# A change to a kernel

A Trainium2 kernel in Tile. Each change is traced through the code before it is run; then its result is given, and at the end why.

## The inputs

From the reference program:

~~~python
D_MODEL = 1024
BATCH = 1
SEQ = 512
DEPTH = 2
HEAD_DIM = 64
MOBA_HEADS = D_MODEL // (2 * HEAD_DIM)
MOBA_BLOCK = 256
MOBA_TOPK = 3
NSA_HEADS = D_MODEL // (2 * HEAD_DIM)
NSA_KV_GROUPS = 2
NSA_HEADS_PER_GROUP = NSA_HEADS // NSA_KV_GROUPS
NSA_CMP_BLOCK = 32
NSA_CMP_STRIDE = 16
NSA_CMP_HIDDEN = 256
NSA_SLC_BLOCK = 64
NSA_TOPN = 16
NSA_WINDOW = 512
NSA_FORCE_SCORE = 1e6
FOX_HEADS = D_MODEL // HEAD_DIM
D_FF = 4 * D_MODEL
REL_BUCKETS = 32
REL_MAX_DISTANCE = 1024
QUERY_BLOCK = 128
SEQ_ALIGN = MOBA_BLOCK
RMS_EPS = 1e-5
NEG_INF = -1e30
MOBA_W = MOBA_HEADS * HEAD_DIM
NSA_W = NSA_HEADS * HEAD_DIM
NSA_KV_W = NSA_KV_GROUPS * HEAD_DIM
EVEN_SPLITS = (MOBA_W, MOBA_W, MOBA_W, NSA_W) + (NSA_KV_W,) * 6 + (3 * NSA_HEADS,)
EVEN_IN = sum(EVEN_SPLITS)
FOX_W = FOX_HEADS * HEAD_DIM
ODD_SPLITS = (FOX_W, FOX_W, FOX_W, FOX_HEADS)
ODD_IN = sum(ODD_SPLITS)
N_BIAS_HEADS = MOBA_HEADS + NSA_HEADS
kernel_name = 'moba_nsa_fox_hybrid_trunk'
def setup_inputs(seed: int = 0) -> dict:
    key = jax.random.key(seed)
    ks = jax.random.split(key, 20)
    f32 = jnp.float32
    def nrm(k, shape, scale):
        return jax.random.normal(k, shape, f32) * scale
    n_even = (DEPTH + 1) // 2
    n_odd = DEPTH // 2
    cmp_in = NSA_CMP_BLOCK * HEAD_DIM
    return {
        'x': nrm(ks[0], (BATCH, SEQ, D_MODEL), 1.0),
        'rel_bias': nrm(ks[1], (REL_BUCKETS, N_BIAS_HEADS), 0.5),
        'mix_norm': 1.0 + nrm(ks[2], (DEPTH, D_MODEL), 0.02),
        'mlp_norm': 1.0 + nrm(ks[3], (DEPTH, D_MODEL), 0.02),
        'even_w_in': nrm(ks[4], (n_even, D_MODEL, EVEN_IN), D_MODEL ** -0.5),
        'even_w_out': nrm(ks[5], (n_even, MOBA_W + NSA_W, D_MODEL), (MOBA_W + NSA_W) ** -0.5),
        'cmp_pos_k': nrm(ks[6], (n_even, NSA_CMP_BLOCK, HEAD_DIM), 0.2),
        'cmp_pos_v': nrm(ks[7], (n_even, NSA_CMP_BLOCK, HEAD_DIM), 0.2),
        'cmp_k_w1': nrm(ks[8], (n_even, cmp_in, NSA_CMP_HIDDEN), cmp_in ** -0.5),
        'cmp_k_w2': nrm(ks[9], (n_even, NSA_CMP_HIDDEN, HEAD_DIM), NSA_CMP_HIDDEN ** -0.5),
        'cmp_v_w1': nrm(ks[10], (n_even, cmp_in, NSA_CMP_HIDDEN), cmp_in ** -0.5),
        'cmp_v_w2': nrm(ks[11], (n_even, NSA_CMP_HIDDEN, HEAD_DIM), NSA_CMP_HIDDEN ** -0.5),
        'odd_w_in': nrm(ks[12], (n_odd, D_MODEL, ODD_IN), D_MODEL ** -0.5),
        'odd_b_forget': 3.0 + nrm(ks[13], (n_odd, FOX_HEADS), 0.5),
        'odd_w_out': nrm(ks[14], (n_odd, FOX_W, D_MODEL), FOX_W ** -0.5),
        'mlp_w1': nrm(ks[15], (DEPTH, D_MODEL, D_FF), D_MODEL ** -0.5),
        'mlp_w2': nrm(ks[16], (DEPTH, D_FF, D_MODEL), D_FF ** -0.5),
        'final_norm': 1.0 + nrm(ks[17], (D_MODEL,), 0.02),
    }
def setup_inputs(seed=0):
    import zlib
    import numpy as np
    out = dict(_drawn_inputs(seed))
    spreads = {}
    factors = {'mix_norm': 5.896, 'cmp_pos_k': 8.0, 'final_norm': 2.875}
    for name, (base, spread) in spreads.items():
        noise = np.random.default_rng([zlib.crc32(name.encode()), seed]).standard_normal(out[name].shape)
        drawn = base * np.exp(spread * noise) if base else spread * noise
        out[name] = __import__('jax').numpy.asarray(drawn.astype(out[name].dtype))
    for name, factor in factors.items():
        out[name] = (out[name] * factor).astype(out[name].dtype)
    return out
~~~

## The kernel

This version passes the check below. Parts that the changes do not touch are left out, as marked.

~~~python
from contextlib import ExitStack
import concourse.bass as bass
import concourse.tile as tile
from concourse import mybir
from concourse.masks import make_identity
F32 = mybir.dt.float32
FR = mybir.dt.float32r
I32 = mybir.dt.int32
AF = mybir.ActivationFunctionType
ALU = mybir.AluOpType
AX = mybir.AxisListType
P = 128
S = 512
D = 1024
NT = S // P
KD = D // P
FF = 4096
HD = 64
NEG = -1e30
SCALE = HD ** -0.5
RMS_EPS = 1e-5
RSQRT_BITS = 0x5F3759DF - (1 << 22) - (1 << 31)
SEG = [0, 128, 384, 768]
PTW = 1280
BANKS = [(0, [(0, 0)]), (512, [(1, 0), (3, 384)]), (1024, [(2, 0)])]
PTOFF = {0: 0, 1: 512, 3: 896, 2: 1024}
BUCKET_START = list(range(16)) + [16, 21, 27, 35, 46, 59, 77, 99, 128, 166, 216, 280, 363, 470]
W_RAW = 1024
MIX0_LOW = "PDPDDPDDDDDPDPDDDPDPDPDPPPDDDPPPDPDPDPPDDDDDDPDDDDPDPPPPDDDPPDPDD"
FOX_LOW = "DDPDDDPPPDPDPDDDDPPDPDDDPDPDPDPDD"
MLP_LOW = "D"
MIX0_CMP = "c1 c0 b k h00 h01 h10 h11 q"
MIX0_ORDER = "b c0 k1 q1 n0 v1 v0 k0 n1 m1 c1 m0 k2 n2 o45 o0 n3 k3 m2 m3 o17 o6 o23"
FOX_ORDER = "v0 f k0 k1 k2 k3 p0 v1 k4 p1 p2 o01 k5 v3 v2 p3 k6 p4 p5 p6 k7 o23 o45 p7 o67"
class Trunk:
    def __init__(self, ctx, tc, I, out):
        self.ctx, self.tc, self.nc, self.I, self.out = ctx, tc, tc.nc, I, out
        self.n = 0
        self.pieces = 0
        self.phase = "D"
        e = ctx.enter_context
        PS = bass.MemoryType.PSUM
        self.const = e(tc.tile_pool(name="const", bufs=1))
        self.sm = e(tc.tile_pool(name="sm", bufs=8))
        self.vh = e(tc.tile_pool(name="vh", bufs=4))
        self.xtp = e(tc.tile_pool(name="xtp", bufs=1))
        self.raw = e(tc.tile_pool(name="raw", bufs=5))
        self.whl = e(tc.tile_pool(name="whl", bufs=3))
        self.ps = e(tc.tile_pool(name="ps", bufs=2, space=PS))
        self.dr = e(tc.tile_pool(name="dr", bufs=1, space=bass.MemoryType.DRAM))
        self.ident = self.const.tile([P, P], F32, name="ident")
        make_identity(self.nc, self.ident)
    def nm(self, s):
        self.n += 1
        return f"{s}_{self.n}"
    def psum(self, tag):
        return self.ps.tile([P, 512], F32, tag=tag, name=self.nm(tag))
    def split(self, srcs, shape, pool):
        nc = self.nc
        a, b = shape
        n = a * b
        raw = self.raw.tile([P, W_RAW], F32, tag="raw", name=self.nm("raw"))
        rv = raw[:, :n].rearrange("p (a b) -> p a b", a=a)
        for c0, c1, src in srcs:
            nc.sync.dma_start(rv[:, :, c0:c1], src)
        def parts(pin=False):
            hl = (pool or self.whl).tile([P, 2, W_RAW], FR, tag="whl", name=self.nm("whl"))
            i0 = nc.scalar.activation(hl[:, 0, :n], raw[:, :n], AF.Copy)
            eng = nc.gpsimd if self.phase[self.pieces % len(self.phase)] == "P" else nc.vector
            self.pieces += 1
            i1 = eng.tensor_tensor(hl[:, 1, :n], raw[:, :n], hl[:, 0, :n].bitcast(F32), op=ALU.subtract)
            if pin:
                self.tc.keep_in_program_order(i0)
                self.tc.keep_in_program_order(i1)
            hv = hl[:, :, :n].rearrange("p t (a b) -> p t a b", a=a)
            return [(hv[:, 0, i], hv[:, 1, i]) for i in range(a)]
        return parts
    def load_cols(self, w, ranges):
        v = w.rearrange("(k p) c -> p k c", p=P)
# ... lines 80 to 82 left out
        for k0 in range(0, v.shape[1], step):
            k1 = min(k0 + step, v.shape[1])
            srcs, c = [], 0
            for lo, hi in ranges:
                srcs.append((c, c + hi - lo, v[:, k0:k1, lo:hi]))
                c += hi - lo
            calls.append(self.split(srcs, (k1 - k0, n), None))
        return calls
    def cols(self, w, ranges):
        return [pair for call in self.load_cols(w, ranges) for pair in call()]
    def rows(self, w, r0, n, pool=None):
        out = []
        for k in range(n):
            v = w[r0 + k * P:r0 + (k + 1) * P, :].rearrange("(k p) c -> p k c", p=P)
            out += self.split([(0, D, v)], (1, D), pool)()
        return out
    def mm3(self, ps, ahl, bhl, first, last):
        mm = self.nc.tensor.matmul
        mm(ps, ahl[0], bhl[0], start=first, stop=False)
        mm(ps, ahl[0], bhl[1], start=False, stop=False)
        mm(ps, ahl[1], bhl[0], start=False, stop=last)
    def proj_t(self, ps, w, c0, x, halves=False, part=None):
        for a, b in ([part] if part else [(0, 512)]):
            for k in range(KD):
                wk = (w[k][0][:, c0:c0 + P], w[k][1][:, c0:c0 + P])
                xk = (x[0][:, k, a:b], x[1][:, k, a:b])
                self.mm3(ps[:, a:b], wk, xk, k == 0, k == KD - 1)
    def proj_n(self, ps, w, n, x, t):
        for k in range(KD):
            wk = (w[k][0][:, :n], w[k][1][:, :n])
            xk = (x[0][:, k, t * P:(t + 1) * P], x[1][:, k, t * P:(t + 1) * P])
            self.mm3(ps[:, :n], xk, wk, k == 0, k == KD - 1)
    def bcast_row(self, tile_ap, row):
        src = bass.AP(tensor=row.tensor, offset=row.offset, ap=[[0, P], [1, D]])
        self.nc.sync.dma_start(tile_ap, src)
    def inv_rms(self, h, cuts, sq_out):
        nc = self.nc
        st = self.sm.tile([P, 8], F32, tag="nrm", name=self.nm("nrm"))
        m, y, u = (st[:, i:i + 1] for i in range(3))
        sq = [st[:, 3 + i:4 + i] for i in range(len(cuts) - 1)]
        for i, q in enumerate(sq):
            nc.scalar.activation(sq_out(i), h[:, cuts[i]:cuts[i + 1]], AF.Square, accum_out=q)
        ssq = sq[0]
        for q in sq[1:]:
            nc.vector.tensor_tensor(m, ssq, q, op=ALU.add)
            ssq = m
        nc.vector.tensor_scalar(m, ssq, 0.5 / D, 0.5 * RMS_EPS, op0=ALU.mult, op1=ALU.add)
        nc.vector.tensor_scalar(y.bitcast(I32), m.bitcast(I32), 1, None, op0=ALU.logical_shift_right)
        nc.vector.tensor_scalar(y.bitcast(I32), y.bitcast(I32), -1, RSQRT_BITS, op0=ALU.mult, op1=ALU.add)
        for _ in range(3):
            nc.vector.scalar_tensor_tensor(u, y, m, y, op0=ALU.mult, op1=ALU.mult)
            nc.vector.scalar_tensor_tensor(y, u, -1.5, y, op0=ALU.add, op1=ALU.mult)
        return y
    def norm(self, h, dst, g):
        y = self.inv_rms(h, (0, D), lambda i: dst)
        for c in (slice(0, D // 2), slice(D // 2, D)):
            self.nc.vector.scalar_tensor_tensor(dst[:, c], h[:, c], y, g[:, c], op0=ALU.mult, op1=ALU.mult)
    def row_tile(self, row, name):
        g = self.raw.tile([P, W_RAW], F32, tag="raw", name=self.nm(name))[:, :D]
        self.bcast_row(g, row)
        return g
    def norm_t(self, hs, g, after=None, pool=None, plain=False):
        nc = self.nc
        xhi = self.xtp.tile([P, KD, S], FR, tag="xhi", name=self.nm("xhi"))
        xlo = self.xtp.tile([P, KD, S], FR, tag="xlo", name=self.nm("xlo"))
        for t in range(NT):
            if pool is None:
                xn = self.raw.tile([P, W_RAW], F32, tag="raw", name=self.nm("xn"))
            else:
                xn = pool.tile([P, PTW], F32, tag="P", name=self.nm("xn"))[:, :D]
            if plain:
                for c in (slice(0, D // 2), slice(D // 2, D)):
                    nc.vector.tensor_tensor(xn[:, c], hs[t][:, c], g[:, c], op=ALU.mult)
            else:
                self.norm(hs[t], xn, g)
            if t == 0 and after is not None:
                after()
            for j in range(2):
                pt = self.psum("pt")
                for i in range(4):
                    k = 4 * j + i
                    nc.tensor.transpose(pt[:, i * P:(i + 1) * P], xn[:, k * P:(k + 1) * P], self.ident)
                pv = pt.rearrange("p (k c) -> p k c", k=4)
                dh = xhi[:, 4 * j:4 * j + 4, t * P:(t + 1) * P]
                dl = xlo[:, 4 * j:4 * j + 4, t * P:(t + 1) * P]
                self.x_act = nc.scalar.activation(dh, pv, AF.Copy)
                self.x_dve = nc.vector.tensor_tensor(dl, pv, dh.bitcast(F32), op=ALU.subtract)
        return xhi, xlo
    def sub(self, out, ps, hi, scale=None):
        if scale is None:
            self.nc.vector.tensor_tensor(out, ps, hi.bitcast(F32), op=ALU.subtract)
        else:
            self.nc.vector.scalar_tensor_tensor(out, ps, scale, hi.bitcast(F32), op0=ALU.mult, op1=ALU.subtract)
    def round(self, out, src):
        self.nc.gpsimd.tensor_scalar(out, src, 1.0, 1.0, op0=ALU.mult, op1=ALU.mult)
    def softmax(self, passes, band, gate):
        nc = self.nc
        pt = self.pP.tile([P, PTW], F32, tag="P", name=self.nm("P"))
        st = self.sm.tile([P, 3, 4], F32, tag="sst", name=self.nm("sst"))
        for qi in range(NT):
            w = P * (qi + 1)
            ps = self.psum("s")
            for i, (q, k) in enumerate(passes):
                nc.tensor.matmul(ps[:, :w], q[:, qi * P:(qi + 1) * P], k[:, :w],
                                 start=i == 0, stop=i == len(passes) - 1)
            seg = pt[:, SEG[qi]:SEG[qi] + w]
            mn, sm, r = (st[:, a, qi:qi + 1] for a in range(3))
            nc.vector.tensor_tensor_reduce(seg, ps[:, :w], band[:, S - w:S], 1.0, 3e38, ALU.add, ALU.min, mn)
            nc.scalar.activation(seg, seg, AF.Exp, bias=mn, scale=-1.0, accum_out=sm)
            nc.vector.reciprocal(r, sm)
            nc.gpsimd.tensor_scalar(seg, seg, r, 1.0 if gate is None else gate[:, qi:qi + 1], op0=ALU.mult, op1=ALU.mult)
        return pt
    def transpose_p(self, p):
        nc = self.nc
        hi = self.pPT.tile([P, PTW], FR, tag="PTh", name=self.nm("PTh"))
        lo = self.pPT.tile([P, PTW], FR, tag="PTl", name=self.nm("PTl"))
        for off, js in BANKS:
            pt = self.psum("pt")
            w = 0
            for j, c in js:
                for qi in range(j, NT):
                    a = SEG[qi] + j * P
                    b = c + (qi - j) * P
                    nc.tensor.transpose(pt[:, b:b + P], p[:, a:a + P], self.ident)
                    w = max(w, b + P)
            nc.scalar.activation(hi[:, off:off + w], pt[:, :w], AF.Copy)
            nc.vector.tensor_tensor(lo[:, off:off + w], pt[:, :w], hi[:, off:off + w].bitcast(F32), op=ALU.subtract)
        return hi, lo
    def pv(self, po, pt, vs, first, last):
        mm = self.nc.tensor.matmul
        js = [0, 1, 3, 2]
        for i, j in enumerate(js):
            w = S - j * P
            o = PTOFF[j]
            mm(po[:, j * P:], vs[j], pt[0][:, o:o + w], start=first and i == 0, stop=False)
            mm(po[:, j * P:], vs[j], pt[1][:, o:o + w], start=False, stop=last and i == 3)
    def combine(self, po, o, lower):
        a, b = (slice(0, HD), slice(HD, P)) if lower else (slice(HD, P), slice(0, HD))
        self.nc.scalar.activation(o[a], po[b], AF.Copy)
        self.nc.vector.tensor_tensor(o[a], po[a], o[a], op=ALU.add)
    def split_o(self, o):
        hl = self.pO.tile([P, 2, S], FR, tag="O", name=self.nm("O"))
        self.round(hl[:, 0], o)
        self.nc.gpsimd.tensor_tensor(hl[:, 1], o, hl[:, 0].bitcast(F32), op=ALU.subtract)
        return hl
    def out_proj(self, w, pairs, os, hs):
        nc = self.nc
        wc = [self.rows(w, P * i, 1)[0] for i in pairs]
        for t in range(NT):
            for n in range(2):
                ps = self.psum("acc")
                for k, o in enumerate(os):
                    self.mm3(ps, (o[:, 0, t * P:(t + 1) * P], o[:, 1, t * P:(t + 1) * P]),
                             (wc[k][0][:, n * 512:(n + 1) * 512], wc[k][1][:, n * 512:(n + 1) * 512]),
                             k == 0, k == len(os) - 1)
                hv = hs[t][:, n * 512:(n + 1) * 512]
                nc.vector.tensor_tensor(hv, ps, hv, op=ALU.add)
    def band_setup(self, pool):
        nc, I = self.nc, self.I
        rb = self.sm.tile([32, 16], F32, tag="rb", name="rb")
        nc.sync.dma_start(rb, I["rel_bias"])
        tb = self.sm.tile([33, 16], F32, tag="tb", name="tb")
        nc.vector.memset(tb, -NEG)
        nc.vector.tensor_scalar(tb[0:32], rb, -1.0, None, op0=ALU.mult)
        eh = pool.tile([33, 640], F32, name="onehot")
        nc.sync.dma_start(eh, I["bucket_onehot"])
        vb = pool.tile([16, 640], F32, name="vb")
# ... lines 250 to 254 left out
        self.vb = self.dr.tile([16, 640], F32, name="bias_rows")
        nc.sync.dma_start(self.vb, vb)
    def band_rows(self, heads):
        nc, vb = self.nc, self.vb
        for h in heads:
            rep = self.dr.tile([1, P, 640], F32, name=f"bias_dram{h}")
            nc.sync.dma_start(rep, vb[h:h + 1].rearrange("p (o c) -> p o c", o=1).to_broadcast([1, P, 640]))
            self.bias_dram[h] = rep
    def band(self, head):
        b = self.pB.tile([P, S], F32, tag="band", name=self.nm("band"))
        sc = self.bias_dram[head]
        self.nc.sync.dma_start(b, bass.AP(tensor=sc.tensor, offset=sc.offset + 127, ap=[[639, P], [1, S]]))
        return b
    def stack_q(self, ps, r):
        o = slice(HD, P) if r.start == 0 else slice(0, HD)
        qs = self.pQ.tile([P, S], FR, tag="QS", name=self.nm("QS"))
        self.nc.scalar.activation(qs[r], ps[r], AF.Copy, scale=-SCALE)
        self.sub(qs[o], ps[r], qs[r], -SCALE)
        return qs
    def stack_k(self, ps, r):
        o = slice(HD, P) if r.start == 0 else slice(0, HD)
        ks = self.pK.tile([P, S], FR, tag="KS", name=self.nm("KS"))
        self.nc.scalar.activation(ks[r], ps[r], AF.Copy)
        self.round(ks[o], ks[r].bitcast(F32))
        return ks
    def flat(self, v):
        return v.rearrange("p a b -> p (a b)")
    def mixer0(self):
        self.phase, self.pieces = MIX0_LOW, 0
        nc, I, tc = self.nc, self.I, self.tc
# ... lines 285 to 287 left out
        with ExitStack() as cx:
            pool = lambda name, bufs: cx.enter_context(tc.tile_pool(name=name, bufs=bufs))
# ... lines 290 to 297 left out
            for t in range(NT):
                xt = self.vh.tile([P, D], F32, tag="vh", name=f"x{t}")
# ... lines 300 to 307 left out
            valid = a1.tile([P, NT], F32, name="valid")
# ... lines 309 to 311 left out
            gates = a1.tile([P, NT, 24], F32, name="gates")
            vm = [a1.tile([P, 8, 2, HD], FR, tag=f"vm{t}", name=f"vm{t}") for t in range(NT)]
            vn = [a1.tile([P, 4, 2, HD], FR, tag=f"vn{t}", name=f"vn{t}") for t in range(NT)]
            def values(wc, n, dsts):
                for t in range(NT):
                    ps = self.psum("acc")
                    self.proj_n(ps, wc, n, x, t)
                    with self.tc.high_priority(offset=0):
                        pv = ps[:, :256].rearrange("p (h d) -> p h d", h=4)
                        nc.scalar.activation(dsts[t][:, :, 0, :], pv, AF.Copy)
                        self.sub(dsts[t][:, :, 1, :], pv, dsts[t][:, :, 0, :])
                    if n > 256:
                        nc.scalar.activation(gates[:, t], ps[:, 256:n], AF.Exp, scale=-1.0)
# ... lines 325 to 327 left out
            def nsa_q(g):
                qs = []
                for i in range(2):
                    c = 1536 + 256 * g + 128 * i
                    wc = self.cols(w, [(c, c + 128)])
                    ps = self.psum("acc")
                    self.proj_t(ps, wc, 0, x)
                    with self.tc.high_priority(offset=0):
                        qs += [self.stack_q(ps, r) for r in (lo, hi)]
                return qs
            kcc = a1.tile([P, 2, 2, 2, 32], FR, name="kcc")
            vcs = [a1.tile([P, 2, HD], FR, tag=f"vc{g}", name=f"vc{g}") for g in range(2)]
            nk = {}
            with tc.tile_pool(name="cmp", bufs=1) as cp:
                blocks, hid, q = {}, {}, {}
                def cmp_in(c):
# ... lines 344 to 346 left out
                    rg = cp.tile([P, 8, 2, 32], F32, tag=f"rg{c}", name=self.nm("rg"))
# ... lines 348 to 356 left out
                def nsa_k():
# ... lines 358 to 363 left out
                    for g, r in enumerate((lo, hi)):
                        o_ = hi if g == 0 else lo
                        for bi in range(2):
                            ks = self.stack_k(pss[bi], r)
                            kl = self.pL.tile([P, S], FR, tag="KL", name=self.nm("KL"))
# ... lines 369 to 394 left out
            def nsa_pair(g, i, qs, ptc):
                o = o2.tile([P, S], F32, tag="o", name=self.nm("o"))
# ... lines 397 to 413 left out
            def moba_qk(i):
# ... lines 415 to 422 left out
                with self.tc.high_priority(offset=0):
                    ks = [self.stack_k(psk, r) for r in (lo, hi)]
                    kl = self.pL.tile([P, S], FR, tag="KL", name=self.nm("KL"))
# ... lines 426 to 428 left out
            def moba_pair(i, qs, ks, kl):
                o = o2.tile([P, S], F32, tag="o", name=self.nm("o"))
                for j, r in enumerate((lo, hi)):
                    head = 2 * i + j
                    with self.prio():
                        b = self.band(head)
                        p = self.softmax([(qs[j], ks[j]), (qs[j][r], kl[r])], b, None)
                        pt = self.transpose_p(p)
                        po = self.psum("o")
                        self.pv(po, pt, [self.flat(vm[t][:, head]) for t in range(NT)], True, True)
                        self.combine(po, o, j == 0)
                return self.split_o(o)
            def moba_v(c):
                values(self.cols(w, [(1024 + 256 * c, 1280 + 256 * c)]), 256, [v[:, 4 * c:4 * c + 4] for v in vm])
# ... lines 443 to 466 left out
    def prio(self):
        return self.tc.high_priority(offset=400)
    def compress_blocks(self, rg, c, cp):
        nc, I = self.nc, self.I
        pos = I["cmp_pos_k" if c == 0 else "cmp_pos_v"][0].rearrange("(c r) d -> c (r d)", r=2)
        pr = cp.tile([16, P], F32, tag="posr", name=self.nm("posr"))
# ... lines 473 to 475 left out
        pT = cp.tile([P, 16], F32, tag="posT", name=self.nm("posT"))
        nc.vector.tensor_copy(pT, pp[:, :16])
        NB = 31
        W = 16 * 2 * NB
        rf = self.pP.tile([P, PTW], F32, tag="P", name=self.nm("rf"))
        rh = self.pPT.tile([P, PTW], FR, tag="PTh", name=self.nm("rh"))
        rl = self.pPT.tile([P, PTW], FR, tag="PTl", name=self.nm("rl"))
        nc.gpsimd.memset(rf[:, W:W + 66], 0.0)
        rv = rf[:, :W].rearrange("p (c g n) -> p c g n", c=16, g=2)
# ... lines 485 to 491 left out
    def compress_hidden(self, ps, blocks, c, part):
        w1 = self.I["cmp_k_w1" if c == 0 else "cmp_v_w1"][0]
        rh, rl = blocks
        wc = self.cols(w1[1024 * part:1024 * (part + 1), :], [(0, 256)])
        for k in range(8):
            cc = 8 * part + k
            a = slice(cc * 62, cc * 62 + P)
            self.mm3(ps[:, :256], (rh[:, a], rl[:, a]), wc[k], cc == 0, cc == 15)
    def compress_act(self, ps, cp):
        nc = self.nc
        sg = cp.tile([62, 256], F32, tag="sg", name=self.nm("sg"))
        nc.scalar.activation(sg, ps[:62, :256], AF.Exp, scale=-1.0)
        nc.vector.tensor_scalar(sg, sg, 1.0, None, op0=ALU.add)
        nc.vector.reciprocal(sg, sg)
        nc.vector.tensor_tensor(sg, ps[:62, :256], sg, op=ALU.mult)
        hp = self.psum("pt")
        for f in range(2):
            nc.tensor.transpose(hp[:, f * P:f * P + 62], sg[:, f * P:(f + 1) * P], self.ident[:62, :62])
        return hp
    def compress_out(self, hps, cp, kcc, vcs):
        nc, I = self.nc, self.I
        hk, hv = hps
        w2 = []
        for c, nm in enumerate(("cmp_k_w2", "cmp_v_w2")):
            t = cp.tile([P, 2, P], F32, tag=f"w2{c}", name=f"w2{c}")
            v = I[nm][0].rearrange("(f p) d -> p f d", p=P)
            nc.sync.dma_start(t[:, :, :HD], v)
            if c == 0:
                nc.sync.dma_start(t[:, :, HD:], v)
            w2.append(t)
        hkt = cp.tile([P, 2, 62], F32, name="hkt")
        for f in range(2):
            nc.vector.tensor_copy(hkt[:, f], hk[:, f * P:f * P + 62])
        pk = self.psum("o")
        for f in range(2):
            nc.tensor.matmul(pk[:, :62], w2[0][:, f], hkt[:, f], start=f == 0, stop=f == 1)
        nc.vector.memset(kcc.bitcast(F32), 0.0)
        pkv = pk[:, :62].rearrange("p (g n) -> p g n", g=2)
        for i, r in enumerate((slice(0, HD), slice(HD, P))):
            nc.scalar.activation(kcc[:, i, :, 0, :31], pkv, AF.Copy)
            self.sub(kcc[r, i, :, 1, :31], pkv[r], kcc[r, i, :, 0, :31])
        hr = cp.tile([P, 2, 2, 4, 32], F32, name="hr")
        nc.gpsimd.memset(hr, 0.0)
        for f in range(2):
            for g in range(2):
                src = hv[:, f * P + 31 * g:f * P + 31 * g + 31].rearrange("p (o n) -> p o n", o=1)
                nc.vector.tensor_copy(hr[:, f, g, :, :31], src.to_broadcast([P, 4, 31]))
        for g in range(2):
            pvv = self.psum("o")
            for f in range(2):
                nc.tensor.matmul(pvv[:, :HD], hr[:, f, g].rearrange("p a b -> p (a b)"), w2[1][:, f, :HD],
                                 start=f == 0, stop=f == 1)
            nc.scalar.activation(vcs[g][:, 0], pvv[:, :HD], AF.Copy)
            self.sub(vcs[g][:, 1], pvv[:, :HD], vcs[g][:, 0])
    def cmp_probs(self, g, qs, kcc, gates, valid, b1):
        nc = self.nc
        ps2 = [self.psum("s") for _ in range(2)]
        for qi in range(NT):
            for j in range(4):
                q = qs[j][:, qi * P:(qi + 1) * P]
                c = (qi % 2) * 256 + j * 64
                nc.tensor.matmul(ps2[qi // 2][:, c:c + 64], q, self.flat(kcc[:, j % 2, g]), start=True, stop=True)
        cb = b1.tile([P, 4, 4, 32], F32, tag="cb", name=self.nm("cb"))
        nc.gpsimd.memset(cb, -NEG)
        for j in range(4):
            b = self.band(8 + 4 * g + j)
            for qi in range(NT):
                n = 8 * qi + 7
                c0 = 415 - 128 * qi
                nc.gpsimd.tensor_copy(cb[:, qi, j, :n], b[:, c0:c0 + 16 * (n - 1) + 1:16])
        cbf = cb.rearrange("p q h n -> p (q h n)")
        for half in range(2):
            pv = ps2[half].rearrange("p (q h t n) -> p q h t n", q=2, h=4, t=2)
            cbh = cb[:, 2 * half:2 * half + 2].rearrange("p q h n -> p (q h) n")
            for part in range(2):
                src = pv[:, :, :, part, :].rearrange("p q h n -> p (q h) n")
                nc.vector.tensor_tensor(cbh, src, cbh, op=ALU.add)
        st = self.sm.tile([P, 2, 16], F32, tag="cst", name=self.nm("cst"))
        cv = cb.rearrange("p q h n -> p (q h) n")
        row = lambda a: a.rearrange("p (a o) -> p a o", o=1).to_broadcast([P, 16, 32])
        nc.vector.tensor_reduce(st[:, 0], cv, axis=AX.X, op=ALU.min)
        nc.vector.tensor_tensor(cv, cv, row(st[:, 0]), op=ALU.subtract)
        nc.scalar.activation(cbf, cbf, AF.Exp, scale=-1.0)
        nc.vector.tensor_reduce(st[:, 1], cv, axis=AX.X, op=ALU.add)
        nc.vector.reciprocal(st[:, 1], st[:, 1])
        r4 = st[:, 1].rearrange("p (q h) -> p q h", q=4)
        ga = gates.rearrange("p t (h b) -> p t h b", b=3)
        nc.vector.tensor_tensor(r4, r4, ga[:, :, 4 * g:4 * g + 4, 0], op=ALU.mult)
        nc.vector.tensor_tensor(r4, r4, valid.rearrange("p (q o) -> p q o", o=1).to_broadcast([P, 4, 4]), op=ALU.mult)
        nc.vector.tensor_tensor(cv, cv, row(st[:, 1]), op=ALU.mult)
        pt = self.psum("pt")
        for qi in range(NT):
            nc.tensor.transpose(pt[:, qi * P:(qi + 1) * P], cbf[:, qi * P:(qi + 1) * P], self.ident)
        th = b1.tile([P, S], FR, tag="ptch", name=self.nm("ptch"))
        tl = b1.tile([P, S], FR, tag="ptcl", name=self.nm("ptcl"))
        nc.scalar.activation(th, pt, AF.Copy)
        self.sub(tl, pt, th)
        return th, tl
    def mlp(self, layer, hs, final=None):
        self.phase, self.pieces = MLP_LOW, 0
        nc, I = self.nc, self.I
        w1, w2 = I["mlp_w1"][layer], I["mlp_w2"][layer]
        with ExitStack() as cx:
            pool = lambda name, bufs: cx.enter_context(self.tc.tile_pool(name=f"{name}{layer}", bufs=bufs))
            m3 = pool("mlpr", 3)
            ma = pool("mlpa", 3)
            mt = pool("mlpt", 2)
            mg = pool("mlpg", 1)
            mw = pool("mlpw", 4)
            mr = pool("mlpraw", 6)
            msp = pool("mlpsp", 10)
            nf = 3
            first = [self.cols(w1, [(P * i, P * i + P)]) for i in range(nf)]
            x = self.norm_t(hs, self.row_tile(I["mlp_norm"][layer], "g"))
            after = self.x_act, self.x_dve
            gf = None
            if final is not None:
                gf = mg.tile([P, D], F32, name="gf")
                self.bcast_row(gf, final)
            def up(s):
                act = [ma.tile([P, 2, 2, S // 2], F32, tag="act", name=self.nm("act")) for _ in range(2)]
                early = {}
                if s == 0:
                    tags = ("acc", "acc", "s")
                    early = {f: self.psum(tags[f]) for f in range(nf)}
                    for part in ((0, 256), (256, 512)):
                        for f in range(nf):
                            self.proj_t(early[f], first[f], 0, x, part=part)
                for f in range(4):
                    if f in early:
                        ps = early[f]
                    else:
                        ps = self.psum("acc")
                        c = 512 * s + P * f
                        self.proj_t(ps, self.cols(w1, [(c, c + P)]), 0, x)
                    r = m3.tile([P, S], F32, tag="r", name=self.nm("r"))
                    nc.scalar.activation(r, ps, AF.Relu)
                    rv = r.rearrange("p (l c) -> p l c", l=2)
                    nc.gpsimd.tensor_tensor(act[f // 2][:, :, f % 2], rv, rv, op=ALU.mult)
                return act
            def parts(src):
                hl = msp.tile([P, 2, S], FR, tag="sp", name=self.nm("sp"))
                nc.scalar.activation(hl[:, 0], src, AF.Copy)
                self.sub(hl[:, 1], src, hl[:, 0])
                return hl
            def combos(act):
                b = [[self.flat(act[j][:, l]) for l in range(2)] for j in range(2)]
                t1 = mt.tile([P, S], F32, tag="t1", name=self.nm("t1"))
                t2 = mt.tile([P, S], F32, tag="t2", name=self.nm("t2"))
                out = {2: parts(b[1][0]), 1: parts(b[0][0])}
                nc.gpsimd.tensor_tensor(t1, b[0][1], b[0][0], op=ALU.subtract)
                nc.gpsimd.tensor_tensor(t2, b[1][1], t1, op=ALU.subtract)
                out[6] = parts(t2)
                nc.gpsimd.tensor_tensor(b[0][1], b[1][1], b[0][1], op=ALU.subtract)
                out[7] = parts(b[0][1])
                nc.gpsimd.tensor_tensor(t2, b[1][0], t2, op=ALU.subtract)
                out[4] = parts(t2)
                out[5] = parts(t1)
                out[3] = parts(b[1][1])
                return out
            def weights(s):
                q = {}
                for j in (1, 0):
                    for i in range(2):
                        raw = mr.tile([P, W_RAW], F32, tag="w", name=self.nm("w"))
                        r0 = 512 * s + 256 * j
                        src = w2[r0:r0 + 256, 512 * i:512 * i + 512].rearrange("(u p) c -> p u c", p=P)
                        nc.sync.dma_start(raw.rearrange("p (u c) -> p u c", u=2), src)
                        q[i + 1, j + 1] = raw
                def behind():
                    e = ExitStack()
                    if s == 0:
                        e.enter_context(self.tc.issue_after(after[0].ins))
                        e.enter_context(self.tc.issue_after(after[1].ins))
                    return e
                def hl(src):
                    t = mw.tile([P, 2, W_RAW], FR, tag="whl", name=self.nm("whl"))
                    with behind():
                        nc.scalar.activation(t[:, 0], src, AF.Copy)
                        nc.vector.tensor_tensor(t[:, 1], src, t[:, 0].bitcast(F32), op=ALU.subtract)
                    return t
                def add(out, a_, b_, op):
                    with behind():
                        nc.vector.tensor_tensor(out, a_, b_, op=op)
                s1 = mr.tile([P, W_RAW], F32, tag="w", name=self.nm("w"))
                yield 2, hl(q[1, 2])
                yield 1, hl(q[1, 1])
                add(s1, q[2, 1], q[2, 2], op=ALU.add)
                add(q[2, 1], q[1, 1], q[2, 1], op=ALU.subtract)
                s2 = q[1, 1]
                add(s2, s1, q[1, 1], op=ALU.subtract)
                yield 6, hl(s2)
                yield 7, hl(q[2, 1])
                yield 4, hl(q[2, 2])
                yield 5, hl(s1)
                add(q[1, 2], q[1, 2], s2, op=ALU.subtract)
                yield 3, hl(q[1, 2])
            half = (slice(0, S), slice(S, D))
            plan = {2: ("y", None, None), 1: ("x", True, (0, 0)), 6: ("x", False, (1, 0)), 7: ("z", True, (1, 1)),
                    4: ("z", False, (1, 0)), 5: ("x", False, (1, 1)), 3: ("x", False, (0, 1))}
            ysum = {}
            def down(s, act):
                bs = combos(act)
                bank = {}
                for n, w in weights(s):
                    where, opens, to = plan[n]
                    for tt in range(2):
                        if where == "y":
                            if s == 0:
                                ysum[tt] = self.psum("pt")
                            ps, opens = ysum[tt], s == 0
                        else:
                            if opens:
                                bank[where, tt] = self.psum("s" if where == "x" else "o")
                            ps = bank[where, tt]
                        for u in range(2):
                            c = slice(256 * u + P * tt, 256 * u + P * tt + P)
                            d = half[u]
                            a_, b_ = (bs[n][:, 0, c], bs[n][:, 1, c]), (w[:, 0, d], w[:, 1, d])
                            mm = lambda l, r, first, last: nc.tensor.matmul(ps, l, r, start=first, stop=last, skip_group_check=True)
                            mm(a_[0], b_[0], opens and u == 0, False)
                            mm(a_[0], b_[1], False, False)
                            mm(a_[1], b_[0], False, u == 1)
                        if where == "y" and s == 7:
                            to = (0, 0)
                        if to is not None:
                            hv = hs[2 * to[1] + tt][:, half[to[0]]]
                            nc.vector.tensor_tensor(hv, ps, hv, op=ALU.add)
                        if s == 7 and final is not None and n in (4, 3):
                            finish(2 * to[1] + tt, n == 3 and tt == 1)
            def finish(t, last):
                xn = self.raw.tile([P, W_RAW], F32, tag="raw", name=self.nm("xn"))[:, :D]
                sq = m3.tile([P, S], F32, tag="r", name=self.nm("sq"))
                y = self.inv_rms(hs[t], (0, S, D), lambda i: sq)
                for sl in half:
                    nc.gpsimd.tensor_tensor(xn[:, sl], hs[t][:, sl], gf[:, sl], op=ALU.mult)
                nc.scalar.activation(xn[:, half[0]], xn[:, half[0]], AF.Copy, scale=y)
                if last:
                    nc.vector.tensor_scalar(xn[:, half[1]], xn[:, half[1]], y, None, op0=ALU.mult)
                else:
                    nc.scalar.activation(xn[:, half[1]], xn[:, half[1]], AF.Copy, scale=y)
                for c in half:
                    nc.sync.dma_start(self.out[0, t * P:(t + 1) * P, c], xn[:, c])
            prev = up(0)
            for s in range(8):
                nxt = up(s + 1) if s < 7 else None
                down(s, prev)
                prev = nxt
    def fox(self, hs):
        self.phase, self.pieces = FOX_LOW, 0
        nc, I = self.nc, self.I
        w = I["odd_w_in"][0]
        wo = I["odd_w_out"][0]
        lo, hi = slice(0, HD), slice(HD, P)
        with ExitStack() as cx:
            pool = lambda name, bufs: cx.enter_context(self.tc.tile_pool(name=name, bufs=bufs))
            self.pP = pool("fP", 3)
            self.pPT = pool("fPT", 2)
            o2 = pool("fo", 2)
            a1 = cx.enter_context(self.tc.tile_pool(name="attf1", bufs=1))
            wv = self.cols(w, [(2048, 2304)])
            x = self.norm_t(hs, self.row_tile(I["mix_norm"][1], "g"))
            band = a1.tile([P, S], F32, name="mband")
            nc.gpsimd.memset(band, 0.0)
            nc.gpsimd.affine_select(band, band, pattern=[[-1, S]], base=384, channel_multiplier=1,
                                    compare_op=ALU.is_ge, fill=-NEG)
            fd = self.dr.tile([16, 8, S], F32, name="fox_rows")
            pq = pool("fQ", 3)
            self.pO = pool("fO", 4)
            V = [a1.tile([P, 16, 2, HD], FR, tag=f"v{t}", name=f"v{t}") for t in range(NT)]
            def values(c):
                wc = wv if c == 0 else self.cols(w, [(2048 + 256 * c, 2304 + 256 * c)])
                for t in range(NT):
                    ps = self.psum("acc")
                    self.proj_n(ps, wc, 256, x, t)
                    dst = V[t][:, 4 * c:4 * c + 4]
                    with self.tc.high_priority(offset=0):
                        pv = ps[:, :256].rearrange("p (h d) -> p h d", h=4)
                        nc.scalar.activation(dst[:, :, 0, :], pv, AF.Copy)
                        self.sub(dst[:, :, 1, :], pv, dst[:, :, 0, :])
            def forget():
                ft = lambda pool_, tag, name, dt: pool_.tile([P, PTW], dt, tag=tag, name=name)
                kv = lambda t_: t_[:, :KD * P].rearrange("p (k c) -> p k c", k=KD)
                fr, fh, fl = (kv(ft(p_, t_, n_, d_)) for p_, t_, n_, d_ in (
                    (self.pP, "P", "fzr", F32), (self.pPT, "PTh", "fzh", FR), (self.pPT, "PTl", "fzl", FR)))
                nc.gpsimd.memset(fr, 0.0)
                nc.sync.dma_start(fr[:, :, :16], w.rearrange("(k p) c -> p k c", p=P)[:, :, 3072:3088])
                bf = a1.tile([16, 1], F32, name="bforget")
                nc.sync.dma_start(bf, I["odd_b_forget"][0].rearrange("(h o) -> h o", o=1))
                nc.scalar.activation(fh, fr, AF.Copy)
                nc.vector.tensor_tensor(fl, fr, fh.bitcast(F32), op=ALU.subtract)
                psz = self.psum("acc")
                for k in range(KD):
                    self.mm3(psz, (fh[:, k], fl[:, k]), (x[0][:, k], x[1][:, k]), k == 0, k == KD - 1)
                ze = ft(self.pP, "P", "ze", F32)
                z, e = ze[:16, :S], ze[:16, S:2 * S]
                nc.vector.tensor_scalar(z, psz[:16], bf, None, op0=ALU.add)
                nc.scalar.activation(e, z, AF.Abs)
                nc.scalar.activation(e, e, AF.Exp, scale=-1.0)
                nc.scalar.activation(e, e, AF.Ln, bias=1.0)
                nc.vector.tensor_scalar(z, z, -1.0, 0.0, op0=ALU.mult, op1=ALU.max)
                nc.vector.tensor_tensor(e, e, z, op=ALU.add)
                n1 = ft(self.pP, "P", "fn", F32)
                n, one = n1[:16, :S], n1[:16, S:2 * S]
                nc.gpsimd.memset(one, 1.0)
                nc.vector.tensor_tensor_scan(n, one, e, 0.0, ALU.mult, ALU.add)
                rows = [ft(self.pPT, t_, f"frow{t_}", FR)[:16, :2 * S].rearrange("p (a b) -> p a b", a=2)
                        for t_ in ("PTh", "PTl")]
                nc.scalar.activation(rows[0][:, 0], n, AF.Copy)
                nc.vector.tensor_tensor(rows[0][:, 1], n, rows[0][:, 0].bitcast(F32), op=ALU.subtract)
                nc.gpsimd.memset(rows[1][:, 0].bitcast(F32), -1.0)
                nc.gpsimd.memset(rows[1][:, 1].bitcast(F32), 1.0)
                for d, r_, a, b in ((0, 1, 0, 1), (1, 1, 0, 1), (2, 0, 0, 2), (4, 0, 0, 2), (6, 1, 1, 2), (7, 1, 1, 2)):
                    nc.sync.dma_start(fd[:, d:d + b - a], rows[r_][:, a:b].bitcast(F32))
            def qk(i):
                wc = self.cols(w, [(128 * i, 128 * i + 128)])
                psq = self.psum("acc")
                self.proj_t(psq, wc, 0, x)
                wc = self.cols(w, [(1024 + 128 * i, 1024 + 128 + 128 * i)])
                psk = self.psum("acc")
                self.proj_t(psk, wc, 0, x)
                st = []
                for j, r in enumerate((lo, hi)):
                    head = 2 * i + j
                    q1 = pq.tile([P, S], FR, tag="Q1", name=self.nm("Q1"))
                    q2 = pq.tile([68, S], FR, tag="Q2", name=self.nm("Q2"))
                    k1 = pq.tile([P, S], FR, tag="K1", name=self.nm("K1"))
                    k2 = pq.tile([68, S], FR, tag="K2", name=self.nm("K2"))
# ... lines 820 to 830 left out
            def pair(i, st):
                o = o2.tile([P, S], F32, tag="o", name=self.nm("o"))
                for j in range(2):
                    head = 2 * i + j
                    q1, k1, q2, k2 = st[j]
                    with self.prio():
                        p = self.softmax([(q1, k1), (q2, k2)], band, None)
                        pt = self.transpose_p(p)
                        po = self.psum("o")
                        self.pv(po, pt, [self.flat(V[t][:, head]) for t in range(NT)], True, True)
                        self.combine(po, o, j == 0)
                return self.split_o(o)
            st, o = {}, {}
            def step(op, arg):
                if op == "v":
                    values(int(arg))
                elif op == "f":
                    forget()
                elif op == "k":
                    st[int(arg)] = qk(int(arg))
                elif op == "p":
                    o[int(arg)] = pair(int(arg), st[int(arg)])
                elif op == "o":
                    pairs = [int(a) for a in arg]
                    self.out_proj(wo, pairs, [o[a] for a in pairs], hs)
            for s in FOX_ORDER.split():
                step(s[0], s[1:])
INS = ["x", "rel_bias", "mix_norm", "mlp_norm", "even_w_in", "even_w_out", "cmp_pos_k", "cmp_pos_v",
       "cmp_k_w1", "cmp_k_w2", "cmp_v_w1", "cmp_v_w2", "odd_w_in", "odd_b_forget", "odd_w_out",
       "mlp_w1", "mlp_w2", "final_norm"]
def bucket_onehot():
    import numpy as np
    d = 511 - np.arange(640)
    e = np.zeros((33, 640), np.float32)
    b = np.searchsorted(np.array(BUCKET_START), np.maximum(d, 0), side="right") - 1
    e[b, np.arange(640)] = d >= 0
    e[32] = d < 0
    return e
def kernel(**inputs):
# ... lines 870 to 873 left out
    arrays, I = {}, {}
    for name in INS:
        a = np.ascontiguousarray(inputs[name])
        arrays[f"in_{name}"] = a
        I[name] = nc.dram_tensor(f"in_{name}", a.shape, mybir.dt.from_np(a.dtype), kind="ExternalInput").ap()
    a = bucket_onehot()
    arrays["in_bucket_onehot"] = a
    I["bucket_onehot"] = nc.dram_tensor("in_bucket_onehot", a.shape, F32, kind="ExternalInput").ap()
    out = nc.dram_tensor("out_0", (1, S, D), F32, kind="ExternalOutput").ap()
    with tile.TileContext(nc, schedule_with_timeline_sim=True) as tc, ExitStack() as ctx:
        trunk = Trunk(ctx, tc, I, out)
        hs = trunk.mixer0()
        trunk.mlp(0, hs)
        trunk.fox(hs)
        trunk.mlp(1, hs, final=I["final_norm"])
# ... lines 889 to 891 left out
~~~

## The check

Each version is built for the chip and then run in the instruction-level simulator with its race detector on. The run must end, and the outputs must be finite and agree with the reference within bounds. A version can fail by a data race, a semaphore race, a deadlock, NaN or inf, wrong values, a read of memory that it has not written, or a refusal by the build. The simulator fills memory that was never written with NaN and refuses most reads of bytes that still belong to an earlier tile. Tile gives a tile its slot at its first write; tiles of one tag take their slots in the order in which the code first writes them, while other ready work may be reordered; a deadlock over slots is found when the kernel is built.

## Change 1, to the kernel above

~~~diff
--- before.py
+++ after.py
@@ -50,6 +50,8 @@
         self.dr = e(tc.tile_pool(name="dr", bufs=1, space=bass.MemoryType.DRAM))
         self.ident = self.const.tile([P, P], F32, name="ident")
         make_identity(self.nc, self.ident)
+        self.ones = self.const.tile([P, P], F32, name="ones")
+        self.nc.gpsimd.memset(self.ones, 1.0)
     def nm(self, s):
         self.n += 1
         return f"{s}_{self.n}"
@@ -133,6 +135,30 @@
             nc.vector.scalar_tensor_tensor(u, y, m, y, op0=ALU.mult, op1=ALU.mult)
             nc.vector.scalar_tensor_tensor(y, u, -1.5, y, op0=ALU.add, op1=ALU.mult)
         return y
+    def inv_rms_row(self, hs, sq_pool, pool):
+        nc = self.nc
+        ssq = pool.tile([P, 2, NT], F32, name=self.nm("ssq"))
+        m, y, u = (pool.tile([P, NT], F32, name=self.nm("nr")) for _ in range(3))
+        for t in range(NT):
+            for i in range(2):
+                sq = sq_pool.tile([P, S], F32, tag="r", name=self.nm("sq"))
+                nc.scalar.activation(sq, hs[t][:, i * S:(i + 1) * S], AF.Square, accum_out=ssq[:, i, t:t + 1])
+        nc.vector.tensor_tensor(m, ssq[:, 0], ssq[:, 1], op=ALU.add)
+        nc.vector.tensor_scalar(m, m, 0.5 / D, 0.5 * RMS_EPS, op0=ALU.mult, op1=ALU.add)
+        nc.vector.tensor_scalar(y.bitcast(I32), m.bitcast(I32), 1, None, op0=ALU.logical_shift_right)
+        nc.vector.tensor_scalar(y.bitcast(I32), y.bitcast(I32), -1, RSQRT_BITS, op0=ALU.mult, op1=ALU.add)
+        for _ in range(3):
+            nc.vector.tensor_tensor(u, y, y, op=ALU.mult)
+            nc.vector.tensor_tensor(u, u, m, op=ALU.mult)
+            nc.vector.scalar_tensor_tensor(y, u, -1.5, y, op0=ALU.add, op1=ALU.mult)
+        diag = sq_pool.tile([P, S], F32, tag="r", name=self.nm("diag"))
+        row = pool.tile([P, S], F32, name=self.nm("yrow"))
+        ps = self.psum("pt")
+        for t in range(NT):
+            nc.gpsimd.tensor_scalar(diag[:, t * P:(t + 1) * P], self.ident, y[:, t:t + 1], 1.0, op0=ALU.mult, op1=ALU.mult)
+        nc.tensor.matmul(ps, self.ones, diag, start=True, stop=True)
+        nc.scalar.activation(row, ps, AF.Copy)
+        return row
     def norm(self, h, dst, g):
         y = self.inv_rms(h, (0, D), lambda i: dst)
         for c in (slice(0, D // 2), slice(D // 2, D)):
@@ -595,15 +621,16 @@
             pool = lambda name, bufs: cx.enter_context(self.tc.tile_pool(name=f"{name}{layer}", bufs=bufs))
             m3 = pool("mlpr", 3)
             ma = pool("mlpa", 3)
-            mt = pool("mlpt", 2)
+            mt = pool("mlpt", 1)
             mg = pool("mlpg", 1)
-            mw = pool("mlpw", 4)
-            mr = pool("mlpraw", 6)
-            msp = pool("mlpsp", 10)
+            mw = pool("mlpw", 3)
+            mr = pool("mlpraw", 5)
+            msp = pool("mlpsp", 13)
             nf = 3
             first = [self.cols(w1, [(P * i, P * i + P)]) for i in range(nf)]
-            x = self.norm_t(hs, self.row_tile(I["mlp_norm"][layer], "g"))
+            x = self.norm_t(hs, self.row_tile(I["mlp_norm"][layer], "g"), plain=True)
             after = self.x_act, self.x_dve
+            row = self.inv_rms_row(hs, m3, mg)
             gf = None
             if final is not None:
                 gf = mg.tile([P, D], F32, name="gf")
@@ -626,8 +653,9 @@
                         self.proj_t(ps, self.cols(w1, [(c, c + P)]), 0, x)
                     r = m3.tile([P, S], F32, tag="r", name=self.nm("r"))
                     nc.scalar.activation(r, ps, AF.Relu)
+                    nc.gpsimd.tensor_tensor(r, r, row, op=ALU.mult)
                     rv = r.rearrange("p (l c) -> p l c", l=2)
-                    nc.gpsimd.tensor_tensor(act[f // 2][:, :, f % 2], rv, rv, op=ALU.mult)
+                    nc.scalar.activation(act[f // 2][:, :, f % 2], rv, AF.Square)
                 return act
             def parts(src):
                 hl = msp.tile([P, 2, S], FR, tag="sp", name=self.nm("sp"))
@@ -712,18 +740,18 @@
                             mm(a_[0], b_[0], opens and u == 0, False)
                             mm(a_[0], b_[1], False, False)
                             mm(a_[1], b_[0], False, u == 1)
-                        if where == "y" and s == 7:
+                        if where == "y" and s == 6:
                             to = (0, 0)
                         if to is not None:
                             hv = hs[2 * to[1] + tt][:, half[to[0]]]
                             nc.vector.tensor_tensor(hv, ps, hv, op=ALU.add)
-                        if s == 7 and final is not None and n in (4, 3):
-                            finish(2 * to[1] + tt, n == 3 and tt == 1)
-            def finish(t, last):
+            def finish(t, cuts):
+                last = len(cuts) > 3
                 xn = self.raw.tile([P, W_RAW], F32, tag="raw", name=self.nm("xn"))[:, :D]
                 sq = m3.tile([P, S], F32, tag="r", name=self.nm("sq"))
-                y = self.inv_rms(hs[t], (0, S, D), lambda i: sq)
-                for sl in half:
+                y = self.inv_rms(hs[t], cuts, lambda i: sq[:, :cuts[i + 1] - cuts[i]])
+                for i in range(len(cuts) - 1):
+                    sl = slice(cuts[i], cuts[i + 1])
                     nc.gpsimd.tensor_tensor(xn[:, sl], hs[t][:, sl], gf[:, sl], op=ALU.mult)
                 nc.scalar.activation(xn[:, half[0]], xn[:, half[0]], AF.Copy, scale=y)
                 if last:
@@ -732,10 +760,28 @@
                     nc.scalar.activation(xn[:, half[1]], xn[:, half[1]], AF.Copy, scale=y)
                 for c in half:
                     nc.sync.dma_start(self.out[0, t * P:(t + 1) * P, c], xn[:, c])
+            def down_plain(s, act):
+                b = [[parts(self.flat(act[j][:, l])) for l in range(2)] for j in range(2)]
+                wcs = [self.rows(w2, 512 * s + 256 * c, 2, (mw, None)[c]) for c in range(2)]
+                for t in range(NT):
+                    c = P * (t % 2)
+                    cuts = (0, 512, 768, 1024) if final is not None and t == NT - 1 else (0, 512, 1024)
+                    for n in range(len(cuts) - 1):
+                        sl = slice(cuts[n], cuts[n + 1])
+                        ps = self.psum("o" if n == 1 else "s")[:, :cuts[n + 1] - cuts[n]]
+                        for i in range(4):
+                            k = slice(256 * (i % 2) + c, 256 * (i % 2) + c + P)
+                            hl = b[i // 2][t // 2]
+                            wc = wcs[i // 2][i % 2]
+                            self.mm3(ps, (hl[:, 0, k], hl[:, 1, k]), (wc[0][:, sl], wc[1][:, sl]), i == 0, i == 3)
+                        hv = hs[t][:, sl]
+                        nc.vector.tensor_tensor(hv, ps, hv, op=ALU.add)
+                    if final is not None:
+                        finish(t, cuts)
             prev = up(0)
             for s in range(8):
                 nxt = up(s + 1) if s < 7 else None
-                down(s, prev)
+                (down if s < 7 else down_plain)(s, prev)
                 prev = nxt
     def fox(self, hs):
         self.phase, self.pieces = FOX_LOW, 0
~~~

### Trace

1. The diff, hunk by hunk.
   - `__init__`: new `ones` [128,128] F32 in `const`, filled by a gpsimd memset.
   - `inv_rms_row`: new `ssq`, three `nr` tiles and `yrow` in `mg`; `sq` and `diag` in `mlpr` tag "r"; one PSUM tile of tag "pt".
   - Pools: `mt` 2 to 1, `mw` 4 to 3, `mr` 6 to 5, `msp` 10 to 13.
   - `norm_t` runs with `plain=True`, and `row` is made after it.
   - `up`: gpsimd multiplies `r` by `row`; ScalarE Square writes `act`.
   - `down`: the "y" bank is added into `hs` at s == 6; the finish calls are removed.
   - `finish`: takes `cuts`, of length 3 or 4.
   - `down_plain`: serves s == 7, with `rows` into `mw` and `self.whl`, and PSUM tags "s" and "o".

2. `ones` is written whole before its only reader, the matmul in `inv_rms_row`. It adds 512 bytes per partition everywhere. The mixer total cannot be formed from the printed lines, and the growth is small. In the mlp pools the changes are -4 KiB (`mt`), -8 (`mw`), -4 (`mr`), +12 (`msp`), about +2 KiB for `yrow` and a few small tiles. With `ones`, mlp still needs less than before.

3. Do the three `nr` tiles share one slot of `mg`, which has one buffer? They carry no tag, and each has its own name from `nm`. In `band_rows`, `rep` tiles come from `dr`, also with one buffer, under one variable name and different names, and are stored in `bias_dram` for later reads. `dr` is a DRAM pool, so this makes it only likely that, without a tag, an explicit name separates slots. `m`, `y`, `u` are distinct.

4. Values of `inv_rms_row`. `ssq[:, i, t:t+1]` is written for i = 0, 1 and t = 0..3, eight cells of eight. `m` is [128,4], equal to half the mean square plus half epsilon. The seed carries a flipped sign bit, so y starts negative; each step `(u - 1.5) * y` flips the sign, and three steps end positive. `y*y*m` replaces `y*m*y`, a difference of rounding only. For t = 0 `diag[:, 0:128]` is ident times y[:,0]; for t = 3 it fills 384:512. All 512 columns are written. Column 128t+c of the product is the sum over p of ident[p,c]·y[p,t], which is y[c,t], on every output partition. That is the token scale in every row.

5. Legality. gpsimd `tensor_scalar` reads SBUF `ident` and a [128,1] F32 column, writing SBUF. The matmul has F32 operands and 512 F32 output columns, exactly one bank; the Trainium skill's PSUM page allows that. ScalarE evacuates it to `yrow`. gpsimd never touches PSUM here: `r` was written to SBUF by the Relu.

6. Is relu(z)·y squared the same as the old activation? y is positive, so relu(z·y) = y·relu(z). `ps` columns are tokens 0..511, and `row` has the same column order. `plain` writes both halves of `xn`, 0:512 and 512:1024, before the transposes. The Square output view `act[f // 2][:, :, f % 2]` is [128,2,256], as is `rv`. The values agree.

7. Tag "r" has three slots. The order of first writes is eight `sq`, then `diag`, then the `r` tiles. Each `sq` is only a discarded output, so its slot frees after one activation. `diag` frees after the matmul, which waits only for `y` and `ones`. The early matmuls of `up(0)` need "acc" and "s" banks and no "r" slot. `issue_after` at s == 0 points at the last casts of `norm_t`, which precede `inv_rms_row` and do not depend on it. No cycle.

8. Tag "pt" has two banks. `norm_t` uses eight tiles, then the row matmul uses one, freed by its ScalarE copy. At s = 0 `ysum[0]` and `ysum[1]` take both. Does anything ask for "pt" while they are held to s = 6? `up`, `combos`, `down_plain` and `finish` ask only for "acc", "s" and "o", so nothing waits there.

9. "y" accumulation. At s = 0, u = 0 starts the bank; s = 1..6 add. At s == 6 `to = (0, 0)` adds the bank into hs[tt], half 0, once per tt. For other n, `to` is reread from `plan`. `down` no longer runs at s = 7, so the old trigger would never fire, and the new one covers all seven contributions.

10. Smaller pools. `weights(s)` first writes four `q` and then `s1`, five tiles for five slots of `mr`. `s1` of s comes before the first `q` of s+1 in tag order, so it is not starved. The `q` tiles of s+1 are plain loads waiting for releases from s. `mw` with three slots holds one weight pair per product; tile 4 waits for the matmuls of tile 1, which need only their `sp` operand and bank. `combos` needs seven `sp` slots of 13. With `mt` at one, `t1` of s+1 waits for `parts(t1)` of s, which waits for no later tile. `t2` is the same.

11. `act` has three slots, while `up(s+1)` is written before `down(s)`. `act[1]` of up(1) waits for the readers of `act[0]` of up(0) in `combos(0)`. Does Square on ScalarE, the engine that also runs `parts`, close a cycle? Slots go out as work is scheduled, and other ready work may be reordered, so `parts` can go ahead of a Square without a slot. `combos(0)` needs no "r", "acc" or `whl` slot. The waiting Square holds an "r" slot only. It closes.

12. `down_plain` indices. act[j][:, l] flattened places feature half u, token c' at 256u + c', with token 256l + c'. For t = 0, i = 0: k = 0:128, b[0][0], weight row block 512s. For t = 2, i = 1: k = 256:384, b[0][1], block 512s+128, feature f = 1. For t = 3, i = 3: c = 128, k = 384:512, b[1][1], wcs[1][1] = rows from 512s+384, f = 3. All match. Four K blocks of 128 cover 512 features.

13. Slots there: four `sp` of 13 stay live, two "whl" of three in `mw` and two of three in `self.whl`. Four raw tiles pass through five slots, and a `split` in `rows` frees each after its two parts are made. `mw` slots wait for down(6), which uses none of `raw` or `self.whl`. PSUM groups start at i == 0 and stop at i == 3, one per bank. n = 0 and n = 2 each take a new tile of "s".

14. `finish` with (0,512,768,1024) uses `st` columns 3, 4, 5 of eight. The sum is m = q0+q1, then m = m+q2. `sq` slices are 512, 256, 256 wide. The multiplies cover 0:1024 before the scaled halves. `last` is true only for four cuts, so only t = 3 of the final layer. hs[t] has received the s = 0..6 additions and its own additions of s = 7 before the call.

15. Weighing. No fault has been found. The riskiest new access is the `yrow` broadcast through `diag` and the "pt" bank, closed by the full write of `diag` over t = 0..3 and the ScalarE copy before `ysum` takes both banks. The remaining doubt is the unprinted mixer space against 512 more bytes, and the schedule with tighter pools. The forecast is that the check is passed.

Verdict before the run: it passes the check (chance of passing: 85 in 100).

### Result

The version passed the check. It also gave the right result on a Trainium2 chip.

## Why change 1 passed

A near version deadlocked:

~~~text
DeadlockException: Deadlock detected!
Tile whl_923_5959 (needed by I-5960, InstActivation from kernel.py::70) is waiting for a slot of tag 'whl' of pool 'mlpw0' (bufs=3); all of that tag's slots are held by whl_917_5944, whl_919_5949, whl_921_5954.
Tile s_928_6018 (needed by I-6019, InstMatmult from kernel.py::103) is waiting for a slot of tag 's' of pool 'ps' (bufs=2); all of that tag's slots are held by s_924_5962, s_926_5990.
Tile o_929_6032 (needed by I-6033, InstMatmult from kernel.py::103) is waiting for a slot of tag 'o' of pool 'ps' (bufs=2); all of that tag's slots are held by o_925_5976, o_927_6004.
[cut]
~~~

From that version to this one:

~~~diff
--- before.py
+++ after.py
@@ -763,5 +763,5 @@
             def down_plain(s, act):
                 b = [[parts(self.flat(act[j][:, l])) for l in range(2)] for j in range(2)]
-                wcs = [self.rows(w2, 512 * s + 256 * c, 2, mw) for c in range(2)]
+                wcs = [self.rows(w2, 512 * s + 256 * c, 2, (mw, None)[c]) for c in range(2)]
                 for t in range(NT):
                     c = P * (t % 2)
~~~

The place that decides between the two versions is the weights of `down_plain`. Two calls of `self.rows` with n = 2 make four "whl" tiles. Every `t` and every `n` reads all four through `wcs[i // 2][i % 2]`, so none is released before the matmuls of t = 3.

The near version passed `mw` for both calls, and `mw` has three slots. Its message says so: `whl_923_5959` waits for a slot of pool `mlpw0` (bufs=3), all held by `whl_917_5944`, `whl_919_5949` and `whl_921_5954`. Those three are the first weights. The group of t = 0 cannot end without the fourth, and the fourth gets no slot until t = 3 has ended.

The waits on "s" and "o" fit as consequences. In layer 0, t = 0 and t = 1 take two banks of each tag, and `s_928_6018` and `o_929_6032` belong to t = 2.

The line `(mw, None)[c]` keeps it right. With `None`, `split` uses `self.whl`, also three slots, so each pool holds two live tiles. The matmuls of `up(7)` release the earlier `self.whl` tiles without needing `down_plain`. The rule comes from the code and the message: tiles of one tag that are live together must not exceed its `bufs`.

The trace in hindsight. The forecast was right. Step 13 decided it: "two "whl" of three in `mw` and two of three in `self.whl`" is the count that the near version broke. Step 15 ranked the `yrow` broadcast as the riskiest access and did not name the weight slots.

Step 7 is false in "which waits only for `y` and `ones`": the matmul also needs `diag` and a bank of tag "pt"; step 8 shows that bank comes free. The other counts agree with the code.

Step 2 left the mixer space open because lines are left out. The pass settles that it fits, and that the smaller pools cause no deadlock.

To carry over. When a loop rereads a whole set of weight tiles on every trip, count the tiles that stay live until the last trip and compare that count with the `bufs` of the tag in the pool that each call is given.
